# A change to a kernel

A Trainium2 kernel in Tile. Each change is traced through the code before it is run; then its result is given, and at the end why.

## The inputs

From the reference program:

~~~python
D_MODEL = 1024
BATCH = 1
SEQ = 1024
DEPTH = 1
HEAD_DIM = D_MODEL // 16
CONV_HEADS = 6
POOL_GROUPS = 4
SGU_HEADS = 6
CONV_W = CONV_HEADS * HEAD_DIM
POOL_W = POOL_GROUPS * HEAD_DIM
SGU_W = SGU_HEADS * HEAD_DIM
D_MIX = CONV_W + POOL_W + SGU_W
D_IN = 3 * CONV_W + POOL_W + 2 * SGU_W
CONV_K = 3
POOL_WINDOWS = (2, 4, 8, 16)
CHUNK = 128
N_EXPERTS = 32
N_GROUPS = 4
EXPERTS_PER_GROUP = N_EXPERTS // N_GROUPS
TOP_K = 2
D_FF = D_MODEL // 2
ROW_BLOCK = 128
ADA_CHUNKS = 6
DEEPNORM_ALPHA = (2 * DEPTH) ** 0.25
DEEPNORM_BETA = (8 * DEPTH) ** -0.25
LN_EPS = 1e-5
kernel_name = "hybrid_conv_pool_sgu_grouped_moe_deepnorm"
_drawn_inputs = setup_inputs
def setup_inputs(seed: int = 0) -> dict:
    key = jax.random.key(seed)
    ks = jax.random.split(key, 24)
    f32 = jnp.float32
    nrm = lambda k, shape, sc: jax.random.normal(k, shape, f32) * sc
    L, D = DEPTH, D_MODEL
    return {
        "x": nrm(ks[0], (BATCH, SEQ, D), 1.0),
        "c": nrm(ks[1], (BATCH, D), 1.0),
        "w_ada": nrm(ks[2], (L, D, ADA_CHUNKS * D), 0.5 * D ** -0.5),
        "b_ada": nrm(ks[3], (L, ADA_CHUNKS * D), 0.01),
        "w_in": nrm(ks[4], (L, D, D_IN), D ** -0.5),
        "conv_w": nrm(ks[5], (L, CONV_K, CONV_W), CONV_K ** -0.5),
        "conv_b": nrm(ks[6], (L, CONV_W), 0.01),
        "pool_w": nrm(ks[7], (L, POOL_GROUPS, HEAD_DIM, HEAD_DIM), HEAD_DIM ** -0.5),
        "pool_scale": 1.0 + nrm(ks[8], (L, POOL_W), 0.1),
        "sgu_ln_g": 1.0 + nrm(ks[9], (L, SGU_W), 0.01),
        "sgu_ln_b": nrm(ks[10], (L, SGU_W), 0.01),
        "sgu_w": nrm(ks[11], (L, SGU_HEADS, CHUNK, CHUNK), CHUNK ** -0.5),
        "sgu_b": 1.0 + nrm(ks[12], (L, SGU_HEADS, CHUNK), 0.01),
        "w_out": nrm(ks[13], (L, D_MIX, D), DEEPNORM_BETA * D_MIX ** -0.5),
        "ln1_g": 1.0 + nrm(ks[14], (L, D), 0.01),
        "ln1_b": nrm(ks[15], (L, D), 0.01),
        "w_router": nrm(ks[16], (D, N_EXPERTS), D ** -0.5),
        "b_router": nrm(ks[17], (N_EXPERTS,), 0.01),
        "w_gate": nrm(ks[18], (L, N_EXPERTS, D, D_FF), D ** -0.5),
        "w_up": nrm(ks[19], (L, N_EXPERTS, D, D_FF), D ** -0.5),
        "w_down": nrm(ks[20], (L, N_EXPERTS, D_FF, D), DEEPNORM_BETA * D_FF ** -0.5),
        "ln2_g": 1.0 + nrm(ks[21], (L, D), 0.01),
        "ln2_b": nrm(ks[22], (L, D), 0.01),
    }
def setup_inputs(seed=0):
    import zlib
    import numpy as np
    out = dict(_drawn_inputs(seed))
    spreads = {}
    factors = {'b_ada': 3.76,
     'conv_b': 23.793,
     'pool_scale': 6.601,
     'sgu_ln_g': 23.529,
     'sgu_ln_b': 37.513,
     'sgu_b': 25.058,
     'ln1_g': 4.267,
     'ln1_b': 4.443,
     'b_router': 5.821,
     'ln2_g': 170.983,
     'ln2_b': 172.814}
    for name, (base, spread) in spreads.items():
        noise = np.random.default_rng([zlib.crc32(name.encode()), seed]).standard_normal(out[name].shape)
        drawn = base * np.exp(spread * noise) if base else spread * noise
        out[name] = __import__('jax').numpy.asarray(drawn.astype(out[name].dtype))
    for name, factor in factors.items():
        out[name] = (out[name] * factor).astype(out[name].dtype)
    return out
~~~

## The kernel

This version passes the check below. Parts that the changes do not touch are left out, as marked.

~~~python
from contextlib import ExitStack
import concourse.bass as bass
import concourse.tile as tile
from concourse import mybir
from concourse._compat import with_exitstack
F32 = mybir.dt.float32
F32R = mybir.dt.float32r
BF = mybir.dt.bfloat16
I32 = mybir.dt.int32
U32 = mybir.dt.uint32
AF = mybir.ActivationFunctionType
OP = mybir.AluOpType
AX = mybir.AxisListType
PSUM = bass.MemoryType.PSUM
DRAM = bass.MemoryType.DRAM
P = 128
D = 1024
S = 1024
NT = S // P
KD = D // P
HD = 64
CW = 6 * HD
PW = 4 * HD
SW = 6 * HD
WINS = (2, 4, 8, 16)
NE = 32
NG = 4
EPG = NE // NG
FF = 512
KF = FF // P
ALPHA = 2.0 ** 0.25
EPS = 1e-5
NOTOK = 1 << 16
@with_exitstack
def hybrid_trunk(ctx: ExitStack, tc: tile.TileContext, x, c, w_ada, b_ada, w_in, conv_w, conv_b,
                 pool_w, pool_scale, sgu_ln_g, sgu_ln_b, sgu_w, sgu_b, w_out, ln1_g, ln1_b,
                 w_router, b_router, w_gate, w_up, w_down, ln2_g, ln2_b, out, dbg=None):
# ... lines 38 to 40 left out
    w_ada, b_ada, w_in, conv_w, conv_b = w_ada[0], b_ada[0], w_in[0], conv_w[0], conv_b[0]
    pool_w, pool_scale, sgu_w, sgu_b = pool_w[0], pool_scale[0], sgu_w[0], sgu_b[0]
    w_out, w_gate, w_up, w_down = w_out[0], w_gate[0], w_up[0], w_down[0]
    const = ctx.enter_context(tc.tile_pool(name="const", bufs=1))
    s8 = ctx.enter_context(tc.tile_pool(name="s8", bufs=8))
    rp = ctx.enter_context(tc.tile_pool(name="rp", bufs=9))
    qp = ctx.enter_context(tc.tile_pool(name="qp", bufs=12))
    sm = ctx.enter_context(tc.tile_pool(name="sm", bufs=2))
    zps = ctx.enter_context(tc.tile_pool(name="zps", bufs=3, space=PSUM))
    tps = ctx.enter_context(tc.tile_pool(name="tps", bufs=2, space=PSUM))
    dram = ctx.enter_context(tc.tile_pool(name="dram", bufs=1, space=DRAM))
    ctx.enter_context(tc.manual_schedule())
    def s8t(shape, name):
        return s8.tile(shape, F32R, tag="s8", name=name)
    def rt(shape, name, dt=F32):
        return rp.tile(shape, dt, tag="r", name=name)
    def qt(shape, name, dt=F32):
        return qp.tile(shape, dt, tag="q", name=name)
    def small(shape, name, dt=F32, bufs=2):
        return sm.tile(shape, dt, name=name, tag=name, bufs=bufs)
    def zp(name):
        return zps.tile([P, 2, 512], F32, tag="z", name=name)
    def tp(name):
        return tps.tile([P, 512], F32, tag="t", name=name)
    def bcast(v, n, parts=P, off=0):
        return bass.AP(tensor=v.tensor, offset=v.offset + off, ap=[[0, parts], [1, n]])
    rows = qt([22, P], "rows")
    nc.scalar.dma_start(rows[0:8], c.rearrange("o (k p) -> (o k) p", p=P))
    nc.scalar.dma_start(rows[8:17], conv_w.rearrange("j (b p) -> (j b) p", p=P))
    nc.scalar.dma_start(rows[17:20], conv_b.rearrange("(b p) -> b p", p=P))
    nc.scalar.dma_start(rows[20:22], pool_scale.rearrange("(b p) -> b p", p=P))
    jp = qt([P, P], "jp", I32)
# ... lines 73 to 79 stand in the diff
    ones = const.tile([P, P], F32, name="ones")
    nc.vector.memset(ones, 1.0)
    ones_b = const.tile([P, P], BF, name="ones_b")
    nc.vector.memset(ones_b, 1.0)
    tid = const.tile([P, NT], I32, name="tid")
    nc.gpsimd.iota(tid, pattern=[[P, NT]], base=0, channel_multiplier=1)
    eid = const.tile([P, NE], F32, name="eid")
    nc.gpsimd.iota(eid, pattern=[[1, NE]], base=0, channel_multiplier=0,
                   allow_small_or_imprecise_dtypes=True)
    gkey = const.tile([P, NG], F32, name="gkey")
    nc.gpsimd.iota(gkey, pattern=[[-1, NG]], base=NG, channel_multiplier=0,
                   allow_small_or_imprecise_dtypes=True)
    rcnt = const.tile([P, 2, 16], F32, name="rcnt")
    cnt = qt([P, 16], "cnt")
    nc.gpsimd.iota(cnt, pattern=[[1, 16]], base=1, channel_multiplier=0,
                   allow_small_or_imprecise_dtypes=True)
    for g, win in enumerate(WINS):
# ... lines 97 to 128 stand in the diff
    nc.vector.tensor_copy(par, pt_ps[:, :22])
# ... lines 130 to 161 stand in the diff
        def row(self, i):
            ps = zp("ada_ps")
            for h in range(2):
                nc.tensor.matmul(ps[:, h], ones, self.acc[:, i * D + h * 512:i * D + (h + 1) * 512],
# ... lines 166 to 179 stand in the diff
        return w
    def split_in(w):
        wh = qt([P, KD, P], "w_hi", F32R)
        nc.scalar.activation(wh, w, AF.Copy)
        wl = qt([P, KD, P], "w_lo", F32R)
# ... lines 185 to 241 stand in the diff
            nc.vector.scalar_tensor_tensor(acc[:, lag:], pr[:, :S - lag], par[:, q:q + 1], acc[:, lag:],
                                           op0=OP.mult, op1=OP.add)
    def pool(b, ps):
        p0 = qt([P, S], "pool0")
        nc.scalar.activation(p0, ps, AF.Copy)
        means = qt([P, S], "poolm")
        cur, width = p0, 1
        while width < WINS[2 * b + 1]:
            nxt = qt([P, S], "poolw")
            nc.vector.tensor_add(nxt[:, width:], cur[:, width:], cur[:, :S - width])
            nc.scalar.activation(nxt[:, :width], cur[:, :width], AF.Copy)
            cur, width = nxt, 2 * width
            for g in (2 * b, 2 * b + 1):
                if WINS[g] == width:
                    sl = slice(HD * (g % 2), HD * (g % 2) + HD)
                    nc.vector.scalar_tensor_tensor(means[sl], cur[sl], 1.0 / width, p0[sl],
                                                   op0=OP.mult, op1=OP.subtract)
                    nc.vector.tensor_mul(means[sl, :width], cur[sl, :width], rcnt[sl, b, :width])
                    nc.vector.tensor_sub(means[sl, :width], means[sl, :width], p0[sl, :width])
        pool_in[b] = means
    def pool_mix(b):
# ... lines 263 to 287 stand in the diff
            for h in range(2):
# ... lines 289 to 298 stand in the diff
        later["ln1"] = ln1 = rt([P, 2, D], "ln1")
        nc.gpsimd.dma_start(ln1[:, 0], bcast(ln1_g[0], D))
        nc.gpsimd.dma_start(ln1[:, 1], bcast(ln1_b[0], D))
        later["mod"] = rt([P, 2, D], "mod")
        for j in (1, 2):
            a = Ada(j)
            for k in range(KD):
                w = a.load(k)
                a.add(k, w)
                if k < KD - 1:
                    yield
            if j == 1:
                later["g1"] = qt([P, D], "g1row")
                nc.scalar.activation(later["g1"], a.row(0), AF.Copy)
                nc.scalar.activation(later["mod"][:, 1], a.row(1), AF.Copy)
            else:
                ps = a.row(0)
                mod = later["mod"]
                nc.vector.scalar_tensor_tensor(mod[:, 0], ps, 1.0, ln1[:, 0], op0=OP.add, op1=OP.mult)
                t = qt([P, D], "t_b2")
                nc.vector.scalar_tensor_tensor(t, ps, 1.0, ln1[:, 1], op0=OP.add, op1=OP.mult)
                nc.vector.tensor_add(mod[:, 1], mod[:, 1], t)
                nc.scalar.activation(g2row, a.row(1), AF.Copy)
                nc.scalar.activation(ln1, ln1, AF.Copy, scale=ALPHA)
# ... lines 323 to 338 stand in the diff
        elif kind == "xc":
            conv(b, flat(ps))
        elif kind == "p":
            pool(b, flat(ps))
        elif kind == "v":
# ... lines 344 to 376 stand in the diff
        nc.sync.dma_start(xres[i], x[2 * i * P:(2 * i + 2) * P].rearrange("(a p) d -> p a d", p=P))
    blocks = list(range(NE))
    blocks.insert(4, NE)
    NBK = len(blocks)
    chunks = []
    for n in range(NBK + 1):
        if n < NBK:
            chunks += [(w_gate, blocks[n], 0), (w_up, blocks[n], 0), (w_gate, blocks[n], 1), (w_up, blocks[n], 1)]
        if n:
            chunks += [(w_down, blocks[n - 1], 0), (w_down, blocks[n - 1], 1)]
    loaded = []
    over = {}
    def any_chunk(w, h):
        t = rt([P, 2048], "w_raw")
        a = w.shape[1] // P // 2
        nc.gpsimd.indirect_dma_start(
            out=t, out_offset=None, in_=w.rearrange("e (p h a) n -> (e p h) (a n)", p=P, h=2, a=a),
            in_offset=bass.IndirectOffsetOnAxis(ap=over["w"][:, h:h + 1], axis=0))
        return t
    def load_chunk():
# ... lines 397 to 400 left out
        if e == NE:
            loaded.append(any_chunk(w, h))
            return
        t = rt([P, 2048], "w_raw")
        nc.sync.dma_start(t, w[e].rearrange("(p a) n -> p (a n)", p=P)[:, h * 2048:(h + 1) * 2048])
        loaded.append(t)
    def split_tile(w):
        wh = s8t([P, 2048], "wh")
        nc.scalar.activation(wh, w, AF.Copy)
        wl = s8t([P, 2048], "wl")
        nc.vector.tensor_sub(wl, w, wh.bitcast(F32))
        return wh, wl
# ... lines 413 to 446 stand in the diff
        nc.scalar.activation(xn, z, AF.Identity, scale=rs, bias=nb_)
        mod, ln1 = later["mod"], later["ln1"]
        nc.vector.tensor_mul(z, xn, mod[:, 0])
        h = qt([P, KD, P], "h2")
        nc.vector.tensor_add(h.rearrange("q k p -> q p k"), z.rearrange("q (p k) -> q p k", k=KD),
                             mod[:, 1].rearrange("q (p k) -> q p k", k=KD))
        hrows[t] = h
        nc.gpsimd.dma_start(hrow[t * P:(t + 1) * P], h.rearrange("q k p -> q (k p)"))
        nc.gpsimd.tensor_tensor(xn, xn, ln1[:, 0], op=OP.mult)
        nc.gpsimd.tensor_tensor(xn, xn, ln1[:, 1], op=OP.add)
# ... lines 457 to 466 stand in the diff
            ps = tp("h2t_ps")
# ... lines 468 to 478 stand in the diff
        pr = small([P, NE], "r_p")
        nc.scalar.activation(pr, lg, AF.Exp, bias=m[:, 1:2], accum_out=m[:, 2:3])
        nc.vector.reciprocal(m[:, 3:4], m[:, 2:3])
        nc.vector.tensor_scalar(pr, pr, m[:, 3:4], None, op0=OP.mult)
        top = small([P, NG, 8], "r_top")
        for g in range(NG):
            nc.vector.max(top[:, g], pr[:, g * EPG:(g + 1) * EPG])
        gs = small([P, NG], "r_gs")
        nc.vector.tensor_add(gs, top[:, :, 0], top[:, :, 1])
        gm = small([P, 2], "r_gm")
        nc.vector.tensor_reduce(gm[:, 0:1], gs, axis=AX.X, op=OP.max)
        nc.vector.scalar_tensor_tensor(gs, gs, gm[:, 0:1], gkey, op0=OP.is_equal, op1=OP.mult)
        nc.vector.tensor_reduce(gm[:, 1:2], gs, axis=AX.X, op=OP.max)
        nc.vector.tensor_scalar(gs, gs, gm[:, 1:2], None, op0=OP.is_equal)
        nc.vector.tensor_scalar(gs, gs, 1.0, 2.0, op0=OP.subtract, op1=OP.mult)
        pv = pr.rearrange("p (g e) -> p g e", g=NG)
        nc.vector.tensor_add(pv, pv, gs[:, :, None].to_broadcast([P, NG, EPG]))
        v8 = small([P, 8], "r_v8")
        nc.vector.max(v8, pr)
        i8 = small([P, 8], "r_i8", U32)
        nc.vector.max_index(i8, v8, pr)
        ef = small([P, 2], "r_ef")
        nc.vector.tensor_copy(ef, i8[:, 0:2])
        oh = small([P, 2, NE], "r_oh")
        for j in range(2):
            nc.vector.tensor_scalar(oh[:, j], eid, ef[:, j:j + 1], None, op0=OP.is_equal)
        mask = small([P, NE], "r_mask", BF)
        nc.vector.tensor_add(mask, oh[:, 0], oh[:, 1])
        pay = small([P, 2, 2], "r_pay", I32, bufs=3)
        nc.vector.tensor_copy(pay[:, :, 0], tid[:, t:t + 1].to_broadcast([P, 2]))
        sw = small([P, 2], "r_sw")
        nc.vector.tensor_add(sw[:, 0:1], v8[:, 0:1], v8[:, 1:2])
        nc.vector.reciprocal(sw[:, 1:2], sw[:, 0:1])
        nc.vector.tensor_scalar(pay.bitcast(F32)[:, :, 1], v8[:, 0:2], sw[:, 1:2], None, op0=OP.mult)
        picks[t] = oh, mask, pay
    def route_b(t):
        oh, mask, pay = picks.pop(t)
        ps = tp("pos_ps")[:, :NE]
        nc.tensor.matmul(ps, before, mask, start=True, stop=t == 0)
        if t:
            nc.tensor.matmul(ps, ones_b, seen, start=False, stop=True)
        nc.vector.tensor_add(seen, seen, mask)
        dst = small([P, NE], "r_dst", bufs=1)
        nc.vector.scalar_tensor_tensor(dst, ps, float(NE), eid, op0=OP.mult, op1=OP.add)
        scr = small([P, NE], "r_scr", bufs=1)
        df = small([P, 2], "r_df")
        for j in range(2):
            nc.vector.scalar_tensor_tensor(scr, dst, 1.0, oh[:, j], op0=OP.mult, op1=OP.mult,
                                           accum_out=df[:, j:j + 1])
        di = small([P, 2], "r_di", I32)
        nc.vector.tensor_copy(di, df)
        for j in range(2):
            nc.gpsimd.memset(spacer, 0.0)
            st = nc.gpsimd.indirect_dma_start(
                out=table, out_offset=bass.IndirectOffsetOnAxis(ap=di[:, j:j + 1], axis=0),
                in_=pay[:, j], in_offset=None)
# ... lines 535 to 559 stand in the diff
    trips = const.tile([P, NE], F32, name="trips")
    trip_i = const.tile([P, 2], I32, name="trip_i")
    rowbase = const.tile([P, 3], F32, name="rowbase")
    nc.gpsimd.iota(rowbase[:, 0:2], pattern=[[1, 2]], base=0, channel_multiplier=2,
                   allow_small_or_imprecise_dtypes=True)
    nc.gpsimd.iota(rowbase[:, 2:3], pattern=[[0, 1]], base=0, channel_multiplier=NE,
                   allow_small_or_imprecise_dtypes=True)
    def count_over():
        ps = tp("cnt_ps")[:, :NE]
        nc.tensor.matmul(ps, ones_b, seen, start=True, stop=True)
        nc.vector.tensor_scalar(left[:, 0], ps, float(-P), None, op0=OP.add)
        nc.vector.memset(left[:, 1], 1.0)
        nc.vector.tensor_scalar(trips, left[:, 0], 0.0, None, op0=OP.is_gt)
        for m in range(1, S // P - 1):
            nc.vector.scalar_tensor_tensor(trips, left[:, 0], float(m * P), trips, op0=OP.is_gt, op1=OP.add)
        tot = small([P, 1], "o_tot")
        nc.vector.tensor_reduce(tot, trips, axis=AX.X, op=OP.add)
        nc.vector.tensor_scalar(trip_i[:, 0:1], tot, -1.0, 0.0, op0=OP.add, op1=OP.max)
    def next_over():
        v8 = small([P, 8], "o_v8")
        nc.vector.max(v8, left[:, 0])
        i8 = small([P, 8], "o_i8", U32)
        nc.vector.max_index(i8, v8, left[:, 0])
        ef = small([P, 2], "o_ef")
        nc.vector.tensor_copy(ef[:, 0:1], i8[:, 0:1])
        oh = small([P, NE], "o_oh")
        nc.vector.tensor_scalar(oh, eid, ef[:, 0:1], None, op0=OP.is_equal)
        scr = small([P, NE], "o_scr")
        nc.vector.scalar_tensor_tensor(scr, left[:, 1], 1.0, oh, op0=OP.mult, op1=OP.mult, accum_out=ef[:, 1:2])
        nc.vector.scalar_tensor_tensor(left[:, 0], oh, float(-P), left[:, 0], op0=OP.mult, op1=OP.add)
        nc.vector.tensor_add(left[:, 1], left[:, 1], oh)
        at = small([P, 3], "o_at")
        nc.vector.tensor_scalar(at[:, 0:1], ef[:, 0:1], float(2 * P), None, op0=OP.mult)
        wi = small([P, 2], "o_wi", I32)
        nc.vector.tensor_scalar(wi, rowbase[:, 0:2], at[:, 0:1], None, op0=OP.add)
        nc.vector.scalar_tensor_tensor(at[:, 1:2], ef[:, 1:2], float(P * NE), ef[:, 0:1], op0=OP.mult, op1=OP.add)
        ti = small([P, 1], "o_ti", I32)
        nc.vector.tensor_add(ti, at[:, 1:2], rowbase[:, 2:3])
        tb = small([P, 2], "o_tb", I32)
        nc.gpsimd.indirect_dma_start(out=tb, out_offset=None, in_=table,
                                     in_offset=bass.IndirectOffsetOnAxis(ap=ti, axis=0))
        over["w"], over["t"] = wi, tb
    count_over()
    next_over()
    xg = [qt([P, D], f"xg{i}") for i in range(3)]
    for g in xg:
        nc.gpsimd.memset(g, 0.0)
    bound = S - 1
    def slots(n):
        e = blocks[n]
        return over["t"] if e == NE else tab[:, e]
    def gather(idx, dst):
        nc.gpsimd.indirect_dma_start(
            out=dst, out_offset=None, in_=hrow, in_offset=bass.IndirectOffsetOnAxis(ap=idx, axis=0),
            bounds_check=bound, oob_is_err=False)
    xs, hs, wsp = {}, {}, {}
    def turn_part(e, src, g):
        if g == 0:
            xs[e] = qt([P, KD, P], "x_hi", F32R), qt([P, KD, P], "x_lo", F32R)
        hi, lo = xs[e]
        ps = tp("xg_ps")
        for j in range(4):
            nc.tensor.transpose(ps[:, j * P:(j + 1) * P], src[:, (4 * g + j) * P:(4 * g + j + 1) * P], ident)
        o = hi[:, 4 * g:4 * g + 4].rearrange("p a b -> p (a b)")
        nc.scalar.activation(o, ps, AF.Copy)
        nc.vector.tensor_sub(lo[:, 4 * g:4 * g + 4].rearrange("p a b -> p (a b)"), ps, o.bitcast(F32))
    def gate_up_part(e, ps, k, m, part):
        hi, lo = xs[e]
        wh, wl = part
        for k in range(k, k + 4):
            o = slice((k % 4) * 512, (k % 4 + 1) * 512)
            nc.tensor.matmul(ps[:, m], hi[:, k], wh[:, o], start=k == 0, stop=False)
            nc.tensor.matmul(ps[:, m], hi[:, k], wl[:, o], start=False, stop=False)
            nc.tensor.matmul(ps[:, m], lo[:, k], wh[:, o], start=False, stop=k == KD - 1)
    GU_ORDER = ((0, 0), (0, 1), (4, 0), (4, 1))
    def swiglu(e, ps):
        gh = qt([P, 2, FF], "m_gh")
# ... lines 637 to 641 left out
    def turn_h(e):
        h = hs.pop(e)
        ps = tp("mh_ps")
        for j in range(KF):
            nc.tensor.transpose(ps[:, j * P:(j + 1) * P], h[:, j], ident)
        hl_ = qt([P, 2, KF, P], "m_hl", F32R)
        hi, lo = hl_[:, 0], hl_[:, 1]
        nc.scalar.activation(hi.rearrange("p a b -> p (a b)"), ps, AF.Copy)
        nc.vector.tensor_sub(lo.rearrange("p a b -> p (a b)"), ps, hi.rearrange("p a b -> p (a b)").bitcast(F32))
        return hi, lo
    def down_part(hl_, ps, i, part):
        hi, lo = hl_
        wh, wl = part
        for k in (2 * i, 2 * i + 1):
            for h in range(2):
                o = slice((k % 2) * D + h * 512, (k % 2) * D + h * 512 + 512)
                nc.tensor.matmul(ps[:, h], hi[:, k], wh[:, o], start=k == 0, stop=False)
                nc.tensor.matmul(ps[:, h], hi[:, k], wl[:, o], start=False, stop=False)
                nc.tensor.matmul(ps[:, h], lo[:, k], wh[:, o], start=False, stop=k == KF - 1)
    def give(ps, wgt, idx):
        o = qt([P, D], "m_o")
        nc.vector.scalar_tensor_tensor(o, flat(ps), wgt, g2row, op0=OP.mult, op1=OP.mult)
        nc.gpsimd.indirect_dma_start(
            out=acc_d, out_offset=bass.IndirectOffsetOnAxis(ap=idx, axis=0), in_=o, in_offset=None,
            bounds_check=bound, oob_is_err=False, compute_op=OP.add)
# ... lines 667 to 679 left out
    gu = [take() for _ in range(4)]
    for n in range(NBK + 1):
        here, nxt = n < NBK, n + 1 < NBK
        if n + 2 < NBK:
            gather(slots(n + 2)[:, 0:1], xg[(n + 2) % 3])
        if here:
            ps = zp("gu_ps")
# ... lines 687 to 690 left out
        if here:
# ... lines 692 to 694 left out
        if n:
            dn.append(take())
        if here:
# ... lines 698 to 701 left out
        if here:
            gate_up_part(n, ps, *GU_ORDER[3], gu[3])
        if nxt:
            gu2.append(take())
        if here:
            swiglu(n, ps)
        if n:
            po = zp("d_ps")
            for i in range(2):
                down_part(hl_, po, i, dn[i])
                if nxt:
                    gu2.append(take())
# ... lines 714 to 718 left out
    trip = nc.values_load(trip_i[0:1, 0:1], min_val=0, max_val=S * 2 // P - 1)
    with tc.For_i(0, trip, 1):
# ... lines 721 to 725 left out
        ps = zp("gu_ps")
        for k, m in GU_ORDER:
            gate_up_part("x", ps, k, m, split_tile(any_chunk((w_gate, w_up)[m], k // 4)))
        swiglu("x", ps)
        hl_ = turn_h("x")
        po = zp("d_ps")
        for i in range(2):
            down_part(hl_, po, i, split_tile(any_chunk(w_down, i)))
        give(po, t.bitcast(F32)[:, 1:2], t[:, 0:1])
# ... lines 735 to 747 stand in the diff
def kernel(**inputs):
    import numpy as _np
    import concourse.bacc as _bacc
    from concourse.bass_utils import run_bass_kernel_spmd as _run
    nc = _bacc.Bacc("TRN2", target_bir_lowering=False, num_devices=1)
    arrays, args = {}, {}
    for name in _INS:
        a = _np.ascontiguousarray(inputs[name])
        arrays[f"in_{name}_dram"] = a
        args[name] = nc.dram_tensor(f"in_{name}_dram", a.shape, mybir.dt.from_np(a.dtype), kind="ExternalInput").ap()
    out = nc.dram_tensor("out_0_dram", (1, S, D), F32, kind="ExternalOutput").ap()
# ... lines 759 to 762 left out
~~~

## The check

Each version is built for the chip and then run in the instruction-level simulator with its race detector on. The run must end, and the outputs must be finite and agree with the reference within bounds. A version can fail by a data race, a semaphore race, a deadlock, NaN or inf, wrong values, a read of memory that it has not written, or a refusal by the build. The simulator fills memory that was never written with NaN and refuses most reads of bytes that still belong to an earlier tile. Tile gives a tile its slot at its first write; tiles of one tag take their slots in the order in which the code first writes them, while other ready work may be reordered; a deadlock over slots is found when the kernel is built.

## Change 1, to the kernel above

~~~diff
--- before.py
+++ after.py
@@ -73,7 +73,7 @@
     nc.gpsimd.iota(jp, pattern=[[1, P]], base=0, channel_multiplier=-1)
     ident = const.tile([P, P], F32, name="ident")
     nc.vector.tensor_scalar(ident, jp, 0.0, None, op0=OP.is_equal)
-    upper = qt([P, P], "upper")
+    upper = const.tile([P, P], F32, name="upper")
     nc.vector.tensor_scalar(upper, jp, 0.0, None, op0=OP.is_ge)
     before = const.tile([P, P], BF, name="before")
     nc.vector.tensor_scalar(before, jp, 0.0, None, op0=OP.is_gt)
@@ -97,32 +97,35 @@
         h0 = HD * (g % 2)
         nc.vector.tensor_scalar(rcnt[h0:h0 + HD, g // 2], cnt[h0:h0 + HD], float(win), None, op0=OP.min)
     nc.vector.reciprocal(rcnt, rcnt)
-    sw_raw = rt([P, 6, P], "sw_raw")
-    nc.gpsimd.dma_start(sw_raw, sgu_w.rearrange("h t s -> t h s"))
+    eps = const.tile([P, 1], F32, name="eps")
+    nc.vector.memset(eps, EPS)
     pw = const.tile([P, 2, P], F32, name="pw")
     nc.gpsimd.memset(pw, 0.0)
-    for g in range(4):
-        h0 = HD * (g % 2)
-        nc.gpsimd.dma_start(pw[h0:h0 + HD, g // 2, h0:h0 + HD], pool_w[g])
     bs = const.tile([P, 3, P], F32, name="bs")
-    for h in range(2):
-        nc.gpsimd.dma_start(bs[h * HD:(h + 1) * HD],
-                            bass.AP(tensor=sgu_b.tensor, offset=sgu_b.offset + h * P,
-                                    ap=[[0, HD], [2 * P, 3], [1, P]]))
     lnv = const.tile([P, 2, SW], F32, name="lnv")
-    nc.gpsimd.dma_start(lnv[:, 0], bcast(sgu_ln_g[0], SW))
-    nc.gpsimd.dma_start(lnv[:, 1], bcast(sgu_ln_b[0], SW))
     wr = const.tile([P, KD, NE], F32, name="wr")
-    nc.gpsimd.dma_start(wr, w_router.rearrange("(p k) e -> p k e", k=KD))
-    br = const.tile([P, NE], F32, name="br")
-    nc.gpsimd.dma_start(br, bcast(b_router, NE))
+    br = const.tile([NE, 1], F32, name="br")
+    def load_params():
+        sw_raw = qt([P, 6, P], "sw_raw")
+        nc.sync.dma_start(sw_raw, sgu_w.rearrange("h t s -> t h s"))
+        for g in range(4):
+            h0 = HD * (g % 2)
+            nc.sync.dma_start(pw[h0:h0 + HD, g // 2, h0:h0 + HD], pool_w[g])
+        for h in range(2):
+            nc.sync.dma_start(bs[h * HD:(h + 1) * HD],
+                              bass.AP(tensor=sgu_b.tensor, offset=sgu_b.offset + h * P,
+                                      ap=[[0, HD], [2 * P, 3], [1, P]]))
+        nc.sync.dma_start(lnv[:, 0], bcast(sgu_ln_g[0], SW))
+        nc.sync.dma_start(lnv[:, 1], bcast(sgu_ln_b[0], SW))
+        nc.sync.dma_start(wr, w_router.rearrange("(p k) e -> p k e", k=KD))
+        nc.sync.dma_start(br, b_router.rearrange("(e o) -> e o", o=1))
+        return sw_raw
     table = dram.tile([S * NE, 2], I32, name="table")
     hrow = dram.tile([S, D], F32, name="hrow")
     acc_d = dram.tile([S, D], F32, name="acc_d")
     fill = qt([P, S * NE // P, 2], "fill", I32)
     nc.gpsimd.memset(fill[:, :, 0], NOTOK)
     nc.gpsimd.memset(fill[:, :, 1], 0)
-    nc.gpsimd.dma_start(table.rearrange("(p j) w -> p (j w)", p=P), fill.rearrange("p j w -> p (j w)"))
     pt_ps = tp("pt_ps")
     nc.tensor.transpose(pt_ps[:, :22], rows, ident[:22, :22])
     par = const.tile([P, 22], F32, name="par")
@@ -130,32 +133,25 @@
     cact = const.tile([P, KD], F32, name="cact")
     nc.scalar.activation(cact, par[:, 0:8], AF.Silu)
     wst = const.tile([P, 6, P], F32, name="wst")
-    for g in range(2):
-        ps = tp("ws_ps")
-        for j in range(3):
-            nc.tensor.transpose(ps[:, j * P:(j + 1) * P], sw_raw[:, 3 * g + j], ident)
-        nc.vector.tensor_mul(wst[:, 3 * g:3 * g + 3], ps[:, :3 * P].rearrange("p (h t) -> p h t", t=P),
-                             upper[:, None, :].to_broadcast([P, 3, P]))
-    def rsqrt(v, n, name):
-        w = small([P, 4, n], "rs" + name)
-        nc.vector.tensor_scalar(w[:, 0], v, EPS, None, op0=OP.add)
-        wi = w.bitcast(I32)
-        nc.vector.tensor_scalar(wi[:, 1], wi[:, 0], 1, None, op0=OP.logical_shift_right)
-        nc.vector.tensor_scalar(wi[:, 2], wi[:, 1], -1.0, float(0x5f3759df), op0=OP.mult, op1=OP.add)
-        for _ in range(4):
-            nc.vector.tensor_mul(w[:, 3], w[:, 2], w[:, 2])
-            nc.vector.scalar_tensor_tensor(w[:, 3], w[:, 3], -0.5, w[:, 0], op0=OP.mult, op1=OP.mult)
-            nc.vector.scalar_tensor_tensor(w[:, 2], w[:, 3], 1.5, w[:, 2], op0=OP.add, op1=OP.mult)
-        return w[:, 2]
+    def turn_ws(sw_raw):
+        for g in range(2):
+            ps = tp("ws_ps")
+            for j in range(3):
+                nc.tensor.transpose(ps[:, j * P:(j + 1) * P], sw_raw[:, 3 * g + j], ident)
+            nc.vector.tensor_mul(wst[:, 3 * g:3 * g + 3], ps[:, :3 * P].rearrange("p (h t) -> p h t", t=P),
+                                 upper[:, None, :].to_broadcast([P, 3, P]))
+    def rstd(o, v):
+        nc.scalar.activation(o, v, AF.Sqrt, bias=eps)
+        nc.vector.reciprocal(o, o)
     class Ada:
         def __init__(self, j):
             self.j = j
             self.acc = rt([P, 2 * D], f"ada_acc{j}")
             nc.gpsimd.memset(self.acc, 0.0)
-            nc.gpsimd.dma_start(self.acc[0:1], b_ada[None, j * 2 * D:(j + 1) * 2 * D])
+            (nc.gpsimd if j else nc.scalar).dma_start(self.acc[0:1], b_ada[None, j * 2 * D:(j + 1) * 2 * D])
         def load(self, k):
             w = rt([P, 2 * D], "ada_w")
-            nc.sync.dma_start(w, w_ada[k * P:(k + 1) * P, self.j * 2 * D:(self.j + 1) * 2 * D])
+            (nc.gpsimd if self.j else nc.sync).dma_start(w, w_ada[k * P:(k + 1) * P, self.j * 2 * D:(self.j + 1) * 2 * D])
             return w
         def add(self, k, w):
             nc.vector.scalar_tensor_tensor(self.acc, w, cact[:, k:k + 1], self.acc, op0=OP.mult, op1=OP.add)
@@ -166,14 +162,16 @@
                                  start=True, stop=True)
             return ps.rearrange("p a b -> p (a b)")
     ada0 = Ada(0)
-    for k in range(KD):
-        w = ada0.load(k)
-        ada0.add(k, w)
+    nc.gpsimd.dma_start(table.rearrange("(p j) w -> p (j w)", p=P), fill.rearrange("p j w -> p (j w)"))
     xt = []
-    for i in range(4):
+    def load_xt(i):
         t = rt([P, 2, D], "x_in")
         nc.sync.dma_start(t, x[2 * i * P:(2 * i + 2) * P].rearrange("(a p) d -> p a d", p=P))
         xt.append(t)
+    load_xt(0)
+    load_xt(1)
+    for k in range(KD):
+        ada0.add(k, ada0.load(k))
     def load_in(c0):
         w = qt([P, KD, P], "w_in")
         nc.sync.dma_start(w, w_in[:, c0:c0 + P].rearrange("(k p) n -> p k n", p=P))
@@ -185,57 +183,59 @@
         nc.vector.tensor_sub(wl, w, wh.bitcast(F32))
         return wh, wl
     G0, C0, X0, P0, U0, V0 = 0, CW, 2 * CW, 3 * CW, 3 * CW + PW, 3 * CW + PW + SW
-    order = [("gc", 0, C0), ("gc", 1, C0 + P), ("gc", 2, C0 + 2 * P),
+    order = [("v", 0, V0), ("v", 1, V0 + P), ("v", 2, V0 + 2 * P),
+             ("gc", 0, C0), ("gc", 1, C0 + P), ("gc", 2, C0 + 2 * P),
              ("xc", 0, X0), ("xc", 1, X0 + P), ("xc", 2, X0 + 2 * P),
+             ("gb", 0, G0), ("gb", 1, G0 + P), ("gb", 2, G0 + 2 * P),
              ("p", 0, P0), ("p", 1, P0 + P),
-             ("v", 0, V0), ("v", 1, V0 + P), ("v", 2, V0 + 2 * P),
-             ("gb", 0, G0), ("gb", 1, G0 + P), ("gb", 2, G0 + 2 * P),
              ("u", 0, U0), ("u", 1, U0 + P), ("u", 2, U0 + 2 * P)]
-    raw = {i: load_in(order[i][2]) for i in range(2)}
-    cs_ps = tp("cs_ps")
-    for j in range(16):
-        nc.tensor.matmul(cs_ps[:, j:j + 1], ada0.acc[:, j * P:(j + 1) * P], ones[:, 0:1], start=True, stop=True)
-    sh1 = const.tile([P, KD], F32, name="sh1")
-    nc.vector.tensor_copy(sh1, cs_ps[:, 0:8])
-    sc1 = const.tile([P, KD], F32, name="sc1")
-    nc.vector.tensor_scalar(sc1, cs_ps[:, 8:16], 1.0, None, op0=OP.add)
+    raw = {i: load_in(order[i][2]) for i in range(3)}
+    load_xt(2)
+    load_xt(3)
+    sw_raw = load_params()
+    raw[3] = load_in(order[3][2])
+    split = {i: split_in(raw.pop(i)) for i in range(3)}
+    cond = const.tile([P, 2, KD], F32, name="cond")
+    for g in range(2):
+        for h in range(2):
+            ps = tp("cs_ps")
+            for j in range(4):
+                c0 = h * D + (4 * g + j) * P
+                nc.tensor.transpose(ps[:, j * P:(j + 1) * P], ada0.acc[:, c0:c0 + P], ident)
+            nc.vector.tensor_reduce(cond[:, h, 4 * g:4 * g + 4], ps.rearrange("p (j q) -> p j q", q=P),
+                                    axis=AX.X, op=OP.add)
+        nc.vector.tensor_scalar(cond[:, 1, 4 * g:4 * g + 4], cond[:, 1, 4 * g:4 * g + 4], 1.0, None, op0=OP.add)
     hh = [s8t([P, 2, S], f"hh{i}") for i in range(4)]
     hl = [s8t([P, 2, S], f"hl{i}") for i in range(4)]
-    split = {0: split_in(raw[0])}
-    for half in range(2):
-        for k in range(KD):
-            ps = tp("xt_ps")
-            for j in range(4):
-                t = half * 4 + j
-                nc.tensor.transpose(ps[:, j * P:(j + 1) * P], xt[t // 2][:, t % 2, k * P:(k + 1) * P], ident)
-            hf = qt([P, 512], "hf")
-            nc.scalar.activation(hf, ps, AF.Identity, scale=sc1[:, k:k + 1], bias=sh1[:, k:k + 1])
-            o = (slice(None), k % 2, slice(half * 512, half * 512 + 512))
-            nc.vector.tensor_copy(hh[k // 2][o], hf)
-            nc.vector.tensor_sub(hl[k // 2][o], hf, hh[k // 2][o].bitcast(F32))
-    split[1] = split_in(raw[1])
-    y = {}
-    def yb(b):
-        if b // 2 not in y:
-            y[b // 2] = rt([P, 2, S], f"y{b // 2}")
-        return y[b // 2][:, b % 2]
-    def z_block(i):
+    def make_h(half, k):
+        ps = tp("xt_ps")
+        for j in range(4):
+            t = half * 4 + j
+            nc.tensor.transpose(ps[:, j * P:(j + 1) * P], xt[t // 2][:, t % 2, k * P:(k + 1) * P], ident)
+        hf = qt([P, 512], "hf")
+        nc.scalar.activation(hf, ps, AF.Identity, scale=cond[:, 1, k:k + 1], bias=cond[:, 0, k:k + 1])
+        o = (slice(None), k % 2, slice(half * 512, half * 512 + 512))
+        nc.vector.tensor_copy(hh[k // 2][o], hf)
+        nc.vector.tensor_sub(hl[k // 2][o], hf, hh[k // 2][o].bitcast(F32))
+    def z_part(i, ps, k, h):
         wh, wl = split[i]
-        ps = zp("z_ps")
-        for k in range(KD):
-            st, en = k == 0, k == KD - 1
-            for h in range(2):
-                rhh = hh[k // 2][:, k % 2, h * 512:(h + 1) * 512]
-                rhl = hl[k // 2][:, k % 2, h * 512:(h + 1) * 512]
-                nc.tensor.matmul(ps[:, h], wh[:, k], rhh, start=st, stop=False)
-                nc.tensor.matmul(ps[:, h], wh[:, k], rhl, start=False, stop=False)
-                nc.tensor.matmul(ps[:, h], wl[:, k], rhh, start=False, stop=en)
-        return ps
-    gc_sb, pool_in = {}, {}
+        st, en = k == 0, k == KD - 1
+        rhh = hh[k // 2][:, k % 2, h * 512:(h + 1) * 512]
+        rhl = hl[k // 2][:, k % 2, h * 512:(h + 1) * 512]
+        nc.tensor.matmul(ps[:, h], wh[:, k], rhh, start=st, stop=False)
+        nc.tensor.matmul(ps[:, h], wh[:, k], rhl, start=False, stop=False)
+        nc.tensor.matmul(ps[:, h], wl[:, k], rhh, start=False, stop=en)
+    y = []
+    def put_y(b, write):
+        if not y:
+            y.extend(rt([P, KD, 2 * P], f"y{i}") for i in range(4))
+        for i in range(4):
+            write(y[i][:, b], slice(2 * i * P, (2 * i + 2) * P))
+    gc_sb, pool_in, conv_acc, mixed = {}, {}, {}, {}
     def conv(b, ps):
         pr = qt([P, S], "prod")
         nc.vector.tensor_mul(pr, ps, gc_sb[b])
-        acc = yb(b)
+        acc = conv_acc[b] = qt([P, S], "conv")
         nc.scalar.activation(acc, pr, AF.Identity, scale=par[:, 14 + b:15 + b], bias=par[:, 17 + b:18 + b])
         for lag in (1, 2):
             q = 14 + b - 3 * lag
@@ -263,25 +263,28 @@
         ps = zp("pm_ps")
         for h in range(2):
             nc.tensor.matmul(ps[:, h], pw[:, b], pool_in[b][:, h * 512:(h + 1) * 512], start=True, stop=True)
-        nc.scalar.activation(yb(3 + b), ps.rearrange("p a b -> p (a b)"), AF.Copy, scale=par[:, 20 + b:21 + b])
+        put_y(3 + b, lambda o, sl: nc.scalar.activation(o, flat(ps)[:, sl], AF.Copy, scale=par[:, 20 + b:21 + b]))
     def flat(ps):
         return ps.rearrange("p a b -> p (a b)")
     vt, vn = {}, []
-    def v_norm(t):
+    v_mv = const.tile([P, NT, 2], F32, name="v_mv")
+    def v_turn(t):
         ps = tp("v_ps")[:, :SW]
         for b in range(3):
             nc.tensor.transpose(ps[:, b * P:(b + 1) * P], vt[b][:, t * P:(t + 1) * P], ident)
+        if t % 4 == 0:
+            vn.append(rt([P, 4, SW], f"vn{t // 4}"))
         st = small([P, 6], "v_st")
         nc.vector.bn_stats(st, ps)
-        mv = small([P, 2], "v_mv")
-        nc.vector.bn_aggr(mv, st)
-        rs = rsqrt(mv[:, 1:2], 1, "v")
-        if t % 4 == 0:
-            vn.append(rt([P, 4, SW], f"vn{t // 4}"))
-        o = vn[t // 4][:, t % 4]
-        nc.vector.tensor_scalar(o, ps, mv[:, 0:1], rs, op0=OP.subtract, op1=OP.mult)
-        nc.gpsimd.tensor_tensor(o, o, lnv[:, 0], op=OP.mult)
-        nc.gpsimd.tensor_tensor(o, o, lnv[:, 1], op=OP.add)
+        nc.vector.bn_aggr(v_mv[:, t], st)
+        nc.scalar.activation(vn[t // 4][:, t % 4], ps, AF.Copy)
+    def v_norm(g):
+        rstd(v_mv[:, 4 * g:4 * g + 4, 1], v_mv[:, 4 * g:4 * g + 4, 1])
+        for j in range(4):
+            o, mv = vn[g][:, j], v_mv[:, 4 * g + j]
+            nc.vector.tensor_scalar(o, o, mv[:, 0:1], mv[:, 1:2], op0=OP.subtract, op1=OP.mult)
+        for i, op in enumerate((OP.mult, OP.add)):
+            nc.gpsimd.tensor_tensor(vn[g], vn[g], lnv[:, i:i + 1].to_broadcast([P, 4, SW]), op=op)
     def sgu_mix(j):
         ps = zp("mix_ps")
         for n in range(NT):
@@ -289,10 +292,9 @@
                 hd = 2 * j + h
                 nc.tensor.matmul(ps[h * HD:(h + 1) * HD, n // 4, (n % 4) * P:(n % 4 + 1) * P],
                                  vn[n // 4][:, n % 4, hd * HD:(hd + 1) * HD], wst[:, hd], start=True, stop=True)
-        m = qt([P, NT, P], "mix")
-        nc.vector.tensor_add(m, flat(ps).rearrange("p (n t) -> p n t", t=P),
+        mixed[j] = qt([P, S], "mix")
+        nc.vector.tensor_add(mixed[j].rearrange("p (n t) -> p n t", t=P), flat(ps).rearrange("p (n t) -> p n t", t=P),
                              bs[:, j:j + 1, :].to_broadcast([P, NT, P]))
-        nc.vector.tensor_mul(yb(5 + j), yb(5 + j), m.rearrange("p n t -> p (n t)"))
     g2row = const.tile([P, D], F32, name="g2row")
     later = {}
     def rest_of_ada():
@@ -323,16 +325,8 @@
             yield
     ada_steps = rest_of_ada()
     nb = len(order)
-    for i, (kind, b, _) in enumerate(order):
-        if i + 2 < nb:
-            raw[i + 2] = load_in(order[i + 2][2])
-        if kind not in ("gc", "u"):
-            next(ada_steps, None)
-            next(ada_steps, None)
-        ps = z_block(i)
-        if kind == "gb" and b == 0:
-            for t in range(NT):
-                v_norm(t)
+    def finish(i, ps):
+        kind, b, _ = order[i]
         if kind == "gc":
             gc_sb[b] = qt([P, S], "gc")
             nc.scalar.activation(gc_sb[b], flat(ps), AF.Copy)
@@ -344,33 +338,57 @@
             vt[b] = qt([P, S], "vt")
             nc.scalar.activation(vt[b], flat(ps), AF.Copy)
         elif kind == "gb":
-            nc.vector.tensor_mul(yb(b), flat(ps), yb(b))
+            put_y(b, lambda o, sl: nc.vector.tensor_mul(o, flat(ps)[:, sl], conv_acc[b][:, sl]))
         else:
-            nc.scalar.activation(yb(5 + b), flat(ps), AF.Copy)
+            put_y(5 + b, lambda o, sl: nc.vector.tensor_mul(o, flat(ps)[:, sl], mixed[b][:, sl]))
+    zs3 = [zp("z_ps") for _ in range(3)]
+    for h in range(2):
+        for k in range(KD):
+            make_h(h, k)
+            for i in range(3):
+                z_part(i, zs3[i], k, h)
+    turn_ws(sw_raw)
+    for i in range(3):
+        finish(i, zs3[i])
+        next(ada_steps, None)
+    split[3] = split_in(raw.pop(3))
+    raw[4] = load_in(order[4][2])
+    split[4] = split_in(raw.pop(4))
+    raw[5] = load_in(order[5][2])
+    for i in range(3, nb):
+        kind, b, _ = order[i]
+        if i + 3 < nb:
+            raw[i + 3] = load_in(order[i + 3][2])
+        if kind == "u":
+            sgu_mix(b)
+        ps = zp("z_ps")
+        for k in range(KD):
+            for h in range(2):
+                z_part(i, ps, k, h)
+        del split[i]
+        for _ in range(3):
+            next(ada_steps, None)
+        if kind == "gc" and b == 0:
+            for t in range(NT):
+                v_turn(t)
+        finish(i, ps)
         if i + 2 < nb:
             split[i + 2] = split_in(raw.pop(i + 2))
-    for _ in ada_steps:
-        pass
-    wo_raw = []
-    for i in range(4):
-        w = rt([P, 2, D], "wo_raw")
-        nc.sync.dma_start(w, w_out[2 * i * P:(2 * i + 2) * P].rearrange("(a p) n -> p a n", p=P))
-        wo_raw.append(w)
+        if kind == "gc" and b < 2:
+            v_norm(b)
+    for p in range(2):
+        pool_mix(p)
     woh, wol = [], []
-    for b in range(2):
-        pool_mix(b)
-    for i in range(4):
-        if i:
-            sgu_mix(i - 1)
-        w = wo_raw[i]
-        nc.vector.tensor_mul(w, w, later["g1"][:, None, :].to_broadcast([P, 2, D]))
-        woh.append(s8t([P, 2, D], f"woh{i}"))
-        wol.append(s8t([P, 2, D], f"wol{i}"))
-        nc.scalar.activation(woh[i], w, AF.Copy)
-        nc.vector.tensor_sub(wol[i], w, woh[i].bitcast(F32))
-    if dbg is not None and "y" in dbg:
-        for i in range(4):
-            nc.sync.dma_start(dbg["y"][2 * i * P:(2 * i + 2) * P].rearrange("(a p) n -> p a n", p=P), y[i])
+    def load_wo(k):
+        w = qt([P, D], "wo_raw")
+        nc.sync.dma_start(w, w_out[k * P:(k + 1) * P])
+        return w
+    def split_wo(k, w):
+        if k % 2 == 0:
+            woh.append(s8t([P, 2, D], "woh"))
+            wol.append(s8t([P, 2, D], "wol"))
+        nc.scalar.activation(woh[-1][:, k % 2], w, AF.Copy)
+        nc.vector.tensor_sub(wol[-1][:, k % 2], w, woh[-1][:, k % 2].bitcast(F32))
     xres = {}
     def load_x(i):
         xres[i] = rt([P, 2, D], "x_res")
@@ -413,34 +431,33 @@
     ysp, hrows, zs, hts = {}, {}, {}, {}
     def split_y(t):
         hi, lo = qt([P, KD, P], "y_hi", F32R), qt([P, KD, P], "y_lo", F32R)
-        for i in range(4):
-            nc.scalar.activation(hi[:, 2 * i:2 * i + 2], y[i][:, :, t * P:(t + 1) * P], AF.Copy)
-        for i in range(4):
-            nc.vector.tensor_sub(lo[:, 2 * i:2 * i + 2], y[i][:, :, t * P:(t + 1) * P],
-                                 hi[:, 2 * i:2 * i + 2].bitcast(F32))
+        v = y[t // 2][:, :, t % 2 * P:(t % 2 + 1) * P]
+        nc.scalar.activation(hi, v, AF.Copy)
+        nc.vector.tensor_sub(lo, v, hi.bitcast(F32))
         ysp[t] = hi, lo
-    def project(t):
-        hi, lo = ysp.pop(t)
-        ps = zp("o_ps")
-        for k in range(KD):
+    def project(t, ps, ks):
+        hi, lo = ysp[t]
+        for k in ks:
             for h in range(2):
                 wh = woh[k // 2][:, k % 2, h * 512:(h + 1) * 512]
                 wl = wol[k // 2][:, k % 2, h * 512:(h + 1) * 512]
                 nc.tensor.matmul(ps[:, h], hi[:, k], wh, start=k == 0, stop=False)
                 nc.tensor.matmul(ps[:, h], hi[:, k], wl, start=False, stop=False)
                 nc.tensor.matmul(ps[:, h], lo[:, k], wh, start=False, stop=k == KD - 1)
-        zs[t] = flat(ps)
     def norm_stats(z, name):
         st = small([P, 2, 6], name + "_st")
         for h in range(2):
             nc.vector.bn_stats(st[:, h], z[:, h * 512:(h + 1) * 512])
         mv = small([P, 2], name + "_mv")
         nc.vector.bn_aggr(mv, st)
-        return mv, rsqrt(mv[:, 1:2], 1, name)
-    def residual(t):
+        rstd(mv[:, 1:2], mv[:, 1:2])
+        return mv
+    def residual(t, ps):
         z = qt([P, D], "z1")
-        nc.vector.scalar_tensor_tensor(z, xres[t // 2][:, t % 2], ALPHA, zs.pop(t), op0=OP.mult, op1=OP.add)
-        mv, rs = norm_stats(z, "n1")
+        nc.vector.tensor_mul(z, flat(ps), later["g1"])
+        nc.vector.scalar_tensor_tensor(z, xres[t // 2][:, t % 2], ALPHA, z, op0=OP.mult, op1=OP.add)
+        mv = norm_stats(z, "n1")
+        rs = mv[:, 1:2]
         nb_ = small([P, 1], "n1_nb")
         nc.vector.scalar_tensor_tensor(nb_, mv[:, 0:1], -1.0, rs, op0=OP.mult, op1=OP.mult)
         xn = qt([P, D], "xn")
@@ -457,10 +474,10 @@
         nc.gpsimd.dma_start(acc_d[t * P:(t + 1) * P], xn)
     seen = const.tile([P, NE], BF, name="seen")
     nc.gpsimd.memset(seen, 0.0)
-    picks = {}
+    picks, logits = {}, {}
     scatters = []
     spacer = const.tile([1, 1], F32, name="spacer")
-    def route_a(t):
+    def route_turn(t):
         h = hrows.pop(t)
         ht = qt([P, KD, P], "h2t")
         for g in range(2):
@@ -468,11 +485,19 @@
             for j in range(4):
                 nc.tensor.transpose(ps[:, j * P:(j + 1) * P], h[:, 4 * g + j], ident)
             nc.scalar.activation(ht[:, 4 * g:4 * g + 4], ps.rearrange("p (a b) -> p a b", b=P), AF.Copy)
-        ps = tp("lg_ps")[:, :NE]
+        hts[t] = ht
+    def route_logits(t):
+        ht = hts.pop(t)
+        ps = tp("lt_ps")
         for k in range(KD):
-            nc.tensor.matmul(ps, ht[:, k], wr[:, k], start=k == 0, stop=k == KD - 1)
-        lg = small([P, NE], "lg", bufs=1)
-        nc.vector.tensor_add(lg, ps, br)
+            nc.tensor.matmul(ps[:NE, :P], wr[:, k], ht[:, k], start=k == 0, stop=k == KD - 1)
+        lt = small([NE, P], "lt")
+        nc.scalar.activation(lt, ps[:NE, :P], AF.Identity, bias=br)
+        lg = tp("lg_ps")[:, :NE]
+        nc.tensor.transpose(lg, lt, ident[:NE, :NE])
+        logits[t] = lg
+    def route_pick(t):
+        lg = logits.pop(t)
         m = small([P, 4], "r_m")
         nc.vector.tensor_reduce(m[:, 0:1], lg, axis=AX.X, op=OP.max)
         nc.vector.tensor_scalar(m[:, 1:2], m[:, 0:1], -1.0, None, op0=OP.mult)
@@ -535,25 +560,36 @@
             for o in scatters:
                 tc.declare_no_dep(st.ins, o.ins, reason="slots of other assignments")
             scatters.append(st)
-    split_y(0)
+    w = [load_wo(k) for k in range(KD)]
     load_x(0)
     load_x(1)
+    for k in range(KD):
+        split_wo(k, w[k])
+        if k == 1:
+            split_y(0)
     for t in range(NT + 2):
-        if t < NT:
-            project(t)
-            if t + 1 < NT:
-                split_y(t + 1)
+        here, before_ = t < NT, 1 <= t <= NT
+        if here:
+            ps = zp("o_ps")
+            project(t, ps, range(0, 6))
+        if t + 1 < NT:
+            split_y(t + 1)
+        if before_:
+            route_turn(t - 1)
+        if t >= 2:
+            route_b(t - 2)
+        if here:
+            project(t, ps, range(6, 8))
+        if before_:
+            route_logits(t - 1)
+        if here:
             if t % 2 == 1 and t // 2 + 2 < 4:
                 load_x(t // 2 + 2)
-            residual(t)
-        if t >= 2:
-            route_b(t - 2)
-        if 1 <= t <= NT:
-            route_a(t - 1)
+            residual(t, ps)
+        if before_:
+            route_pick(t - 1)
         if t >= 3:
             load_chunk()
-    if dbg is not None and "h2" in dbg:
-        hh_ = const.tile([P, NT, D], F32, name="dbgh")
     tab = const.tile([P, NE, 2], I32, name="tab")
     nc.sync.dma_start(tab, table[0:P * NE].rearrange("(p e) w -> p e w", p=P))
     left = const.tile([P, 2, NE], F32, name="left")
@@ -735,13 +771,17 @@
     ln2 = rt([P, 2, D], "ln2")
     nc.sync.dma_start(ln2[:, 0], bcast(ln2_g[0], D))
     nc.sync.dma_start(ln2[:, 1], bcast(ln2_b[0], D))
+    zt = []
     for t in range(NT):
-        z = qt([P, D], "z2")
-        nc.sync.dma_start(z, acc_d[t * P:(t + 1) * P])
-        mv, rs = norm_stats(z, "n2")
+        if t % 2 == 0:
+            zt.append(rt([P, 2, D], "z2"))
+        nc.sync.dma_start(zt[-1][:, t % 2], acc_d[t * P:(t + 1) * P])
+    for t in range(NT):
+        z = zt[t // 2][:, t % 2]
+        mv = norm_stats(z, "n2")
         nc.vector.scalar_tensor_tensor(z, z, mv[:, 0:1], ln2[:, 0], op0=OP.subtract, op1=OP.mult)
-        nc.vector.scalar_tensor_tensor(z, z, rs, ln2[:, 1], op0=OP.mult, op1=OP.add)
-        nc.sync.dma_start(out[t * P:(t + 1) * P], z)
+        nc.vector.scalar_tensor_tensor(z, z, mv[:, 1:2], ln2[:, 1], op0=OP.mult, op1=OP.add)
+        nc.scalar.dma_start(out[t * P:(t + 1) * P], z)
 _INS = ["x", "c", "w_ada", "b_ada", "w_in", "conv_w", "conv_b", "pool_w", "pool_scale", "sgu_ln_g", "sgu_ln_b",
         "sgu_w", "sgu_b", "w_out", "ln1_g", "ln1_b", "w_router", "b_router", "w_gate", "w_up", "w_down",
         "ln2_g", "ln2_b"]
~~~

### Trace

1. The diff in order.
 - `upper` moves from tag q to const.
 - `eps` is new; parameter loads move into `load_params` on sync; `br` becomes `[NE,1]`; `sw_raw` moves from tag r to q.
 - The `table` fill DMA moves later.
 - `turn_ws` replaces the inline loop; `rstd` (Sqrt, reciprocal) replaces `rsqrt`; Ada DMAs change queues.
 - Two of the x loads come earlier; `order` puts v first; `cond` comes from transposes and a reduce; `make_h` and `z_part` interleave over three `z` tiles.
 - `y` becomes four `[P,KD,256]` tiles by token pair; `conv_acc` and `mixed` are q tiles; `v_turn` and `v_norm` split.
 - `w_out` loads go to q in eight tiles; the g1 product moves into `residual`.
 - Routing splits into turn, logits (transposed) and pick; `z2` goes to tag r.

2. `upper`: it was a q tile. `turn_ws` now reads it after many q tiles, and const holds it. The write `tensor_scalar(upper, jp, ...)` precedes. Closed.

3. Are parameters written before use? `pw` is memset on gpsimd, then four 64x64 blocks are loaded by sync; the first reader is `pool_mix`. `bs`, `lnv`, `wr`, `br` are read after `load_params()` runs. `table` is filled from `fill` before any scatter in `route_b`. Tile orders each pair by access history.

4. Is `cond` the same value? For g, h, j the column start is `h*D+(4g+j)*P`. The transpose puts the column on the partition, and the reduce over q sums the 128 partials, which the ones-matmul did before. h=0 is shift, h=1 is scale plus 1.0, added once per g over `4g:4g+4`. `make_h` takes scale from index 1 and bias from index 0. The values match.

5. PSUM: `zs3` takes all three z slots (six banks), and `tps` has two. During the interleave only `tp` is requested besides, so `make_h` never waits on a z slot. Each accumulation group (i,h) owns a bank: `[P,2,512]` fp32 gives 2 KiB per h. Starts at k=0 clear only that bank, by the Trainium skill's PSUM page, so interleaving three groups loses nothing. The first three `next(ada_steps)` only load and add. Later z requests follow `finish`.

6. Tag r, nine slots: does y plus the rest overflow? Start: acc0, x0, x1 leave six for `ada_w`, each freed by its add; x2 and x3 follow. Ada steps: 16 loads (8 per j), with three steps at the start and three per block from i=3: 6, 9, 12, 15 after i=6, finished in i=7. `y` is first written at i=9 (gb 0). Live then: ln1, mod, vn0, vn1, y0..y3 = 8. Before that: ln1, mod, acc, vn0, vn1 and at least four for `ada_w`. xres0 is the ninth; xres1 waits for vn, whose last readers are the `sgu_mix` matmuls coded earlier.
   At t=1, y0 has been read by split_y(0) and split_y(1), giving ln1, mod, y1..y3, xres0..2 = 8. At t=3 `split_y(4)` is past y1: ln1, mod, y2, y3, xres1..3, one chunk = 8. At t=9 seven chunks are live with the others dead. No cycle.

7. Tag q, twelve slots. After the first splits: six split tiles, `sw_raw`, raw3 = 8, plus `hf`. At i=3: vt0..2, split3, split4, raw5, raw6 = 9. At i=5 after gc2: split6, raw7, raw8, gc0..2, g1row = 8, and split7 raises it to 10. At i=6: conv acc and prod reach 10. At i=13: raw16 after split13 is freed gives g1, means0, split14, raw15, raw16 = 6; pool adds p0, cur, nxt, means = 10. At i=16 it is lower. `load_wo` needs 8 plus g1row = 9. In the last loop g1, two y pairs, z1, xn, h2, h2t stay under 12. All releases come from code written earlier, so no slot wait closes a cycle.

8. Tag s8: hh, hl fill eight. `woh`, `wol` take eight after the last `z_part`; first writes alternate in creation order. The down projection weights come after project(7). Closed.

9. Index order of `raw` and `split`: raw 0..3, then 4 and 5 are loaded. Loop i=3 loads 6 and splits 5; i=13 loads 16 and splits 15; i=14 splits 16; i=16 has split16. With nb=17, no key is missing. `del split[i]` follows the z_parts.

10. v path: `v_turn` copies each transposed row block into `vn[t//4][:, t%4]` and its mean and variance into `v_mv[:, t]`. i=3 runs all eight; `v_norm(0)` follows in i=3 and `v_norm(1)` in i=4. Both complete in code before `sgu_mix` at i=14. VectorE `bn_stats` and the ScalarE copy read one bank; Tile serializes same-bank pairs. GpSimd touches only SBUF here.

11. y path: `put_y` writes token columns `2iP..` into `y[i][:, b]`. b covers gb 0..2, pool 3..4, u 5..7: all eight before `split_y(0)`. `t % 2 * P` selects the token block. `conv_acc[b]` exists from i=6..8 before gb 9..11, and `mixed[b]` is written just before u.

12. Projection: w row block k matches y channel k. Scaling columns of w_out by g1 equals scaling ps by `later["g1"]`, which exists since i=5. `residual` then adds `ALPHA*x`. Only one operand per VectorE instruction is PSUM.

13. Router: `wr[:,k]` is stationary `[128,32]`, `ht[:,k]` moving `[128,128]`, out `[32,128]`. Bias `br` is per expert partition. The transpose back uses `ident[:32,:32]`. `lg` stays in PSUM until `route_pick`; between them only `load_x` and `residual` run, with no `tp`. At t=9 `route_b(7)` finds picks from t=8.

14. Sqrt with bias eps: variance is non-negative, so reciprocal is finite. `mv[:,1:2]` in place then holds rstd, used in both norms.

15. Space: r 73728, q 49152, s8 65536 = 188416. const about 17312: 2400 small masks and iotas with `eps`, 6656 parameters, 3232 br/par/cact/wst, 4224 cond/v_mv/g2row, 800 the rest. small about 4700, of which `lt` is 1024. Total near 210428 against about 212,800. Growth is about 1.2 KB. Tiles in left-out lines are not counted, so a margin near 2.4 KB remains with some doubt.

16. Final loop: four `z2` tiles plus ln2 = 5 slots of r; each half is loaded before `norm_stats`.

17. Forecast: no fault met. The riskiest new access is the y and vn occupation of tag r, closed by Ada ending in i=7 before `put_y` at i=9. The remaining doubt is the tight space total.

Verdict before the run: it passes the check (chance of passing: 81 in 100).

### Result

The version passed the check.

## Why change 1 passed

A near version deadlocked:

~~~text
DeadlockException: Deadlock detected!
Tile v_ps_1231 (needed by I-1232, InstMatmult from kernel.py::274) is waiting for a slot of tag 't' of pool 'tps' (bufs=2); all of that tag's slots are held by v_ps_1214, v_ps_1223.
Tile w_lo_1212 (needed by I-1213, InstTensorTensor from kernel.py::183) is waiting for a slot of tag 'q' of pool 'qp' (bufs=12); all of that tag's slots are held by conv_721, conv_788, g1row_640, vt_1017, vt_1092, vt_1149, w_hi_1151, w_hi_1210, w_in_1041, w_in_1098, w_in_1155, w_lo_1153.
If the tiles on a line above must be live at the same time, raise bufs= for their tag or give some of them another tag.
  line 801, in kernel: with tile.TileContext(nc) as tc:
~~~

From that version to this one (the hunks that bear on the fault; one other is left out):

~~~diff
--- before.py
+++ after.py
@@ -184,9 +184,9 @@
         return wh, wl
     G0, C0, X0, P0, U0, V0 = 0, CW, 2 * CW, 3 * CW, 3 * CW + PW, 3 * CW + PW + SW
-    order = [("gc", 0, C0), ("gc", 1, C0 + P), ("gc", 2, C0 + 2 * P),
+    order = [("v", 0, V0), ("v", 1, V0 + P), ("v", 2, V0 + 2 * P),
+             ("gc", 0, C0), ("gc", 1, C0 + P), ("gc", 2, C0 + 2 * P),
              ("xc", 0, X0), ("xc", 1, X0 + P), ("xc", 2, X0 + 2 * P),
+             ("gb", 0, G0), ("gb", 1, G0 + P), ("gb", 2, G0 + 2 * P),
              ("p", 0, P0), ("p", 1, P0 + P),
-             ("v", 0, V0), ("v", 1, V0 + P), ("v", 2, V0 + 2 * P),
-             ("gb", 0, G0), ("gb", 1, G0 + P), ("gb", 2, G0 + 2 * P),
              ("u", 0, U0), ("u", 1, U0 + P), ("u", 2, U0 + 2 * P)]
     raw = {i: load_in(order[i][2]) for i in range(3)}
@@ -351,15 +351,13 @@
     for i in range(3):
         finish(i, zs3[i])
-        for _ in range(2):
-            next(ada_steps, None)
+        next(ada_steps, None)
     split[3] = split_in(raw.pop(3))
     raw[4] = load_in(order[4][2])
     split[4] = split_in(raw.pop(4))
-    for i in range(5, 7):
-        raw[i] = load_in(order[i][2])
+    raw[5] = load_in(order[5][2])
     for i in range(3, nb):
         kind, b, _ = order[i]
-        if i + 4 < nb:
-            raw[i + 4] = load_in(order[i + 4][2])
+        if i + 3 < nb:
+            raw[i + 3] = load_in(order[i + 3][2])
         if kind == "u":
             sgu_mix(b)
@@ -369,16 +367,16 @@
                 z_part(i, ps, k, h)
         del split[i]
-        for _ in range(2):
+        for _ in range(3):
             next(ada_steps, None)
+        if kind == "gc" and b == 0:
+            for t in range(NT):
+                v_turn(t)
         finish(i, ps)
         if i + 2 < nb:
             split[i + 2] = split_in(raw.pop(i + 2))
-        if kind == "v" and b == 0:
-            for p in range(2):
-                pool_mix(p)
-        if kind == "gb" and b < 2:
-            for t in range(4 * b, 4 * b + 4):
-                v_turn(t)
+        if kind == "gc" and b < 2:
             v_norm(b)
+    for p in range(2):
+        pool_mix(p)
     woh, wol = [], []
     def load_wo(k):
~~~

Tag `q` (12 slots) is where the near version ran out. The near version put v after xc and p and called `v_turn` at gb, after `split_in(raw.pop(i + 2))`. At its first gb block, the tiles wanted together were conv 2, `g1row` 1, `vt` 3, the next block's split pair 2, the new pair 2 and `w_in` 3, which makes 13. The message lists twelve of them as holders and `w_lo_1212` as the waiter.

`w_lo` is written by `tensor_sub` on VectorE, whose instructions `tc.manual_schedule()` keeps in the order written. The `bn_stats` that would free `v_ps_1214` and `v_ps_1223` likely stands behind it. So `v_ps_1231` gets no slot of tag `t`, and the next block's z matmuls, coded behind its transpose on TensorE, do not free the split pair that they read. The three `vt` stay live as well: the near version turned only four `t` per gb block, so they are needed until the second gb block in any case.

Here v comes first in `order`. The lines `if kind == "gc" and b == 0:` and `v_turn(t)` for all eight t stand before `finish` and the split, so `vt` dies before any conv tile exists. The load-ahead is `i + 3`. At the first gc block 9 tiles are live before the z matmuls. Afterwards split 4, raw 5 and 6, `gc0` and split 5 make 7. The peaks of the later blocks are at most 10. The deciding rule comes from the message: the live tiles of a tag must fit its bufs.

On a chip. No chip run of this version is shown, and a pass in the simulator leaves that open.

The trace in hindsight. The forecast was right. Step 7 decided it: its counts of 9, 8 and 10 live `q` tiles against twelve slots hold on recount, and the result settles that no slot cycle remains. Step 17 named tag `r` as the riskiest, while the near run broke on `q`.

Step 12 is false in "which exists since i=5": three steps run before the loop and three per block, so the eighth, which writes `g1row`, runs in i=4. The pass also settles the space doubt of step 15, which rested on rounded sums and left-out tiles. Steps 6 and 8 touch left-out chunk code only lightly.

To carry over. When blocks are reordered or loads are issued further ahead, count the live tiles of each tag at every split in code order. Check also whether the work that frees the long-lived tiles is issued before the next instruction that needs a slot on the same in-order engine.
